# A change to a kernel

A Trainium2 kernel in raw Bass. Each change is traced through the code before it is run; then its result is given, and at the end why.

## The inputs

From the reference program:

~~~python
D_MODEL = 1024
BATCH = 1
SEQ = 512
DEPTH = 1
DEC_BATCH = 8
DEC_SEQ = 1
PAST_LEN = 2048
PAGE_SIZE = 128
H_A = 4
DK_A = 128
DV_A = 128
W_QK_A = H_A * DK_A
W_V_A = H_A * DV_A
C_CONV = 2 * W_QK_A + W_V_A
CONV_W = 4
CHUNK = 64
H_B = 8
HD_B = 64
W_B = H_B * HD_B
MOBA_BLOCK = 256
MOBA_TOPK = 3
Q_BLOCK = 64
ROPE_THETA = 500000.0
ROT_DIM = HD_B // 4
D_FF = 4 * D_MODEL
EPS = 1e-6
SPLIT_SIZES = (C_CONV, W_V_A, H_A, H_A, W_B, W_B, W_B, D_MODEL, D_MODEL)
N_IN = C_CONV + W_V_A + 2 * H_A + 3 * W_B + 2 * D_MODEL
F32 = jnp.float32
kernel_name = 'hybrid_gated_delta_moba_step'
_drawn_inputs = setup_inputs
def setup_inputs(seed: int = 0) -> dict:
    key = jax.random.key(seed)
    keys = jax.random.split(key, 20)
    n_pages = PAST_LEN // PAGE_SIZE
    n_pool = (DEC_BATCH * n_pages * 5) // 4
    def normal(k, shape, scale):
        return jax.random.normal(k, shape, F32) * scale
    def gain(k, shape):
        return 1.0 + normal(k, shape, 0.02)
    perm = jax.random.permutation(keys[4], n_pool)
    page_table = perm[:DEC_BATCH * n_pages].reshape(DEC_BATCH, n_pages).astype(jnp.int32)
    dt = jnp.exp(jax.random.uniform(keys[9], (DEPTH, H_A), F32, math.log(1e-3), math.log(1e-1)))
    return {
        'x_prompt': normal(keys[0], (BATCH, SEQ, D_MODEL), 1.0),
        'x_sample': normal(keys[1], (DEC_BATCH, DEC_SEQ, D_MODEL), 1.0),
        'cache_k': normal(keys[2], (DEPTH, n_pool, PAGE_SIZE, H_B, HD_B), 1.0),
        'cache_v': normal(keys[3], (DEPTH, n_pool, PAGE_SIZE, H_B, HD_B), 1.0),
        'page_table': page_table,
        'state_delta': normal(keys[5], (DEPTH, DEC_BATCH, H_A, DK_A, DV_A), 0.05),
        'state_conv': normal(keys[6], (DEPTH, DEC_BATCH, CONV_W - 1, C_CONV), 1.0),
        'norm1_w': gain(keys[7], (DEPTH, D_MODEL)),
        'w_in': normal(keys[8], (DEPTH, D_MODEL, N_IN), D_MODEL ** -0.5),
        'conv_w': normal(keys[10], (DEPTH, CONV_W, C_CONV), CONV_W ** -0.5),
        'a_log': jnp.log(jax.random.uniform(keys[11], (DEPTH, H_A), F32, 1.0, 16.0)),
        'dt_bias': dt + jnp.log(-jnp.expm1(-dt)),
        'delta_norm_w': gain(keys[12], (DEPTH, DV_A)),
        'w_proj_a': normal(keys[13], (DEPTH, W_V_A, D_MODEL), W_V_A ** -0.5),
        'w_proj_b': normal(keys[14], (DEPTH, W_B, D_MODEL), W_B ** -0.5),
        'w_out': normal(keys[15], (DEPTH, D_MODEL, D_MODEL), D_MODEL ** -0.5),
        'norm2_w': gain(keys[16], (DEPTH, D_MODEL)),
        'w_up': normal(keys[17], (DEPTH, D_MODEL, D_FF), D_MODEL ** -0.5),
        'w_down': normal(keys[18], (DEPTH, D_FF, D_MODEL), D_FF ** -0.5),
        'norm_f_w': gain(keys[19], (D_MODEL,)),
    }
def setup_inputs(seed=0):
    import zlib
    import numpy as np
    out = dict(_drawn_inputs(seed))
    spreads = {}
    factors = {'delta_norm_w': 65.478,
     'norm2_w': 9.353,
     'norm_f_w': 23.397,
     'cache_k': 4.447,
     'cache_v': 4.073}
    for name, (base, spread) in spreads.items():
        noise = np.random.default_rng([zlib.crc32(name.encode()), seed]).standard_normal(out[name].shape)
        drawn = base * np.exp(spread * noise) if base else spread * noise
        out[name] = jnp.asarray(drawn.astype(out[name].dtype))
    for name, factor in factors.items():
        out[name] = (out[name] * factor).astype(out[name].dtype)
    return out
~~~

## The kernel

This version passes the check below. Parts that the changes do not touch are left out, as marked.

~~~python
from contextlib import ExitStack
import numpy as np
import concourse.bass as bass
from concourse import mybir
ALU = mybir.AluOpType
ACT = mybir.ActivationFunctionType
AX = mybir.AxisListType
F32 = mybir.dt.float32
F32R = mybir.dt.float32r
I32 = mybir.dt.int32
U8 = mybir.dt.uint8
P = 128
DM = 1024
SEQ = 512
NS = 8
NT = SEQ + NS
KT = DM // P
PAST = 2048
PAGE = 128
NPAGE = PAST // PAGE
HA, DA = 4, 128
CC = 3 * HA * DA
CW = 4
HB, DB = 8, 64
# ... lines 25 to 30 left out
EPS = 1e-6
# ... lines 32 to 35 left out
NA = HB * SEQ // P
# ... lines 37 to 43 left out
U_GATE = N1
U_MERGE = U_GATE + 16
U_OUT = U_MERGE + 8
GATES_EARLY = 3
U_MLP = U_OUT + 8
NU = U_MLP + 64
# ... lines 50 to 55 stand in the diff
LAG = 4
TURN_AFTER = 3
VALUES = {"sums": 1, "decays": 1, "products": 1, "start": 1, "right": 1, "inverse_k": 1, "new_v": 1, "new_state": 1,
          "normalise": 1, "turn_out": 1}
def delta_order():
    slots = [[(stage, c) for c in range(p, NCH, 2) for stage in STAGES] for p in range(2)]
# ... lines 62 to 72 left out
R_N1, R_N2, R_CW, R_DN, R_N = 0, 8, 16, 64, 65
# ... lines 74 to 96 left out
class Link:
    def __init__(self, eng, sem):
        self.eng, self.sem, self.n = eng, sem, 0
    def __call__(self, ins):
        self.n = self.n + 1
        ins.then_inc(self.sem, 1)
        self.eng.wait_ge(self.sem, self.n)
def hybrid_step(nc, const_f, const_m, x_prompt, x_sample, cache_k, cache_v, page_table, state_delta, state_conv,
# ... lines 105 to 107 left out
    ht_dram = nc.dram_tensor("ht_dram", [P, KT, NT], F32, kind="Internal").ap()
    xp, xs = x_prompt[0], x_sample.rearrange("b s d -> (b s) d")
    ck = cache_k[0].rearrange("n l h d -> n l (h d)")
    cv = cache_v[0].rearrange("n l h d -> n l (h d)")
    with ExitStack() as ctx:
        pos = [16512]
        def at(name, shape, dt=F32, offset=None):
            size = int(np.prod(shape[1:])) * (1 if dt == U8 else 4)
            if offset is None:
                offset = pos[0]
                pos[0] += (size + 31) // 32 * 32
            return nc.alloc_sbuf_tensor_at(name, shape, dt, offset=offset)
# ... lines 120 to 123 left out
        w_high = at("w_high", [P, 2, KT, P], F32R)
        w_low = at("w_low", [P, 2, KT, P], F32R)
# ... lines 126 to 128 left out
        xh = at("xh", [P, KT, NT], F32R)
        xl = at("xl", [P, KT, NT], F32R)
        ht_at = pos[0]
        ht = at("ht", [P, KT, NT])
        gate_a = at("gate_a", [P, 8, NT], F32, ht_at)
        probt = at("probt", [P, 2, 512], F32, ht_at + 6 * NT * 4)
        cf = at("cf", [P, K_N])
        cm = at("cm", [P, 2, LEVELS, P], U8)
        fw = at("fw", [P, R_N])
# ... lines 138 to 140 left out
        ss = at("ss", [P, 8])
        rstd = at("rstd", [P, 8])
# ... lines 143 to 161 left out
        s1 = at("s1", [P, 64])
# ... lines 163 to 169 left out
        rb = at("rb", [P, NT])
# ... lines 171 to 184 left out
        junk = at("junk", [P, DM], F32, r2 + 16640)
        xn = at("xn", [P, 2, NT], F32, r2 + 16640 + 4096)
        r1 = pos[0]
        ring = at("ring", [P, 4, 2, WB], F32, r1)
        lg = at("lg", [P, NS, HB, NPAGE], F32, r1 + 16384)
        mtv = at("mtv", [P, 4, WB], F32, r1 + 20480)
        cmf = at("cmf", [P, 2, LEVELS, P], F32, r1 + 20480)
        vnew = at("vnew", [P, HA, DA], F32, r1 + 20480)
        st = at("st", [P, 2, HA, DA], F32, r1 + 22528)
        vb0 = at("vb0", [P, WB], F32, r1 + 26624)
# ... lines 195 to 200 stand in the diff
        mq = at("mq", [P, 2, NT], F32, r1 + 67712)
        pre = at("pre", [P, 2, 3 + SEQ], F32, r1 + 71872)
        cvr = at("cvr", [P, 2, SEQ], F32, r1 + 76000)
        scr = at("scr", [3 * NS, CC], F32, r1 + 71872)
        baf = at("baf", [8, NT], F32, r1 + 80128)
        qt = at("qt", [P, 4, SEQ], F32, r1 + 61568)
        kt = at("kt", [P, 4, SEQ], F32, r1 + 69760)
        prob = at("prob", [P, 2, 512], F32, r1 + 77952)
        d0 = r1 + 61568
# ... lines 210 to 224 left out
        sqh = at("sqh", [P, 2, NT], F32, r1 + 33280)
        ssum = at("ssum", [P, NT], F32, r1 + 37440)
        rel = at("rel", [P, 2, NT], F32, r1 + 39520)
        uu = at("uu", [P, 2, NT], F32, r1 + 43680)
        wf = at("wf", [P, DM], F32, r1 + 61568)
        yy = at("yy", [P, 2, DM], F32, r1 + 65664)
        assert r1 + 82208 <= 229376, r1 + 82208
        ps = ctx.enter_context(nc.psum_tensor("ps", [P, 8 * 512], F32))
        def bank(b, n=512, rows=P):
            return ps[0:rows, b * 512:b * 512 + n]
        def unit_ps(b):
            return ps[:, b * 1024 + 256:b * 1024 + 256 + NT]
        ident, ones = cf[:, K_ID:K_ID + P], cf[:, K_ONE:K_ONE + P]
        def sem(name):
            return ctx.enter_context(nc.semaphore(name))
# ... lines 240 to 255 stand in the diff
            qgt_out ktr_turned kt_out kk_sums an_ready qk_sums qkt_ready d_ready e_turned e_out lv_q0 lv_q1 lv_q_out0 lv_q_out1
            lv_e0 lv_e1 lv_e_out0 lv_e_out1 lv_d0 lv_d1 lv_d_out0 lv_d_out1 wt_sums wt_out vn_sums vn_new o_sums s_sums s_out osq_out on_ms on_root
            on_ready on_turned on_gated ona_h_out ona_l_out sm_t1 sm_outer sm_outer_out gate_out mix_ready
            mh_out ml_out h_out sq2_out ssum_ready hx_h hx_l rel_out relsq_out uu_ready uh_out ul_out yt_turned
# ... lines 260 to 271 stand in the diff
        once_at = {name: (engine, i) for engine, steps in once.items() for i, name in enumerate(steps)}
        once_done = dict.fromkeys(once, 0)
        def did(name):
            engine, i = once_at[name]
            assert once_done[engine] == i, name
            once_done[engine] += 1
            return once_sem[engine], 1
        def done(name):
            engine, i = once_at[name]
            return once_sem[engine], i + 1
        def w_source(u):
            def cut(w, row, col):
                return w[row:row + 512, col:col + P].rearrange("(k p) m -> p k m", p=P)
# ... lines 285 to 296 left out
        def load_unit(eng, u):
            if u >= 4:
                eng.wait_ge(S_lo, u - 3)
            for half, src in enumerate(w_source(u)):
                eng.dma_start(w_raw[:, u % 4, 4 * half:4 * half + 4, :], src).then_inc(w_landed[u % 4], 16)
        S_hi, S_lo = w_split_hi, w_split_lo
        def split_high(act, u, base=0):
            s = u % 4
            act.wait_ge(w_landed[s], 32 * (u // 4 + 1) + base * 8)
            if not isinstance(base, int) or base + u >= 2:
                act.wait_ge(unit_done, base + (u - 1))
            act.activation(w_high[:, u % 2], w_raw[:, s], ACT.Copy).then_inc(S_hi, 1)
        def split_low(dve, u, base=0):
            dve.wait_ge(S_hi, base + (u + 1))
            dve.tensor_tensor(w_low[:, u % 2], w_raw[:, u % 4], w_high[:, u % 2].bitcast(F32),
                              ALU.subtract).then_inc(S_lo, 1)
        def product(pe, u, out, rhs_h, rhs_l, ks=range(KT), before_k=None, first=0, whole=None):
            n, last = whole or len(ks), None
            for i, k in enumerate(ks):
                if before_k is not None:
                    before_k(i)
                for w, x in ((w_high, rhs_h), (w_high, rhs_l), (w_low, rhs_h)):
                    for a, b in ((0, 256), (256, NT)):
                        last = pe.matmul(out[:, a:b], w[:, u % 2, k, :], x[:, i, a:b],
                                         start=(first + i == 0 and w is w_high and x is rhs_h),
                                         stop=(first + i == n - 1 and w is w_low), skip_group_check=True)
# ... lines 323 to 328 stand in the diff
            return (GATES_EARLY - 1) * KT * (n + 1) // NA
        def low_done(i):
            return S["v_low_dve" if i % 2 else "v_low_pool"], i // 2 + 1
# ... lines 332 to 349 stand in the diff
            npool = cache_k.shape[1]
            def stream(cache, first, base, b=None):
                for r in range(8):
                    if b is not None:
                        taken, count = low_done(r + 4)
                        sp.wait_ge(taken, b * 4 + (count - 4))
                    elif r >= 4 or not first:
# ... lines 357 to 376 left out
            for u in range(U_GATE + 12, U_MLP):
                load_unit(sp, u)
                if u == U_GATE + 12:
                    sp.wait_ge(S["s_out"], NCH)
                    sp.dma_start(sd_prompt[0, 0].rearrange("h d e -> d h e"), st[:, NCH % 2]).then_inc(stored, 16)
                if u == U_MERGE + 4:
                    sp.wait_ge(S["sm_outer_out"], 8)
                    sp.dma_start(sd_sample[0].rearrange("b h d e -> d (b h) e"), state[:]).then_inc(stored, 16)
                if u >= U_OUT:
                    j = u - U_OUT
                    sp.wait_ge(S["mix_ready"], j + 1)
                    sp.dma_start(ht[:, j], ht_dram[:, j]).then_inc(ht_landed, 16)
# ... lines 389 to 399 left out
            sp.dma_start(wf[:], bc(norm_f_w.rearrange("(o n) -> o n", o=1), [P, DM])).then_inc(wf_landed, 16)
            for t in range(5):
                sp.wait_ge(S["y_out"], t + 1)
                if t < 4:
                    sp.dma_start(y_prompt[0, t * P:(t + 1) * P, :], yy[:, t % 2]).then_inc(stored, 16)
                else:
                    sp.dma_start(y_sample.rearrange("b s d -> (b s) d"), yy[0:NS, 0]).then_inc(stored, 16)
                if t < 3:
                    sp.wait_ge(stored, 16 * (4 + t))
            sp.wait_ge(stored, 16 * 8)
            sp.wait_ge(stored_kv, 16 * 4)
            sp.wait_ge(stored_cs, 16 * 2)
        @block.gpsimd
        def _(g):
            g.wait_ge(S["qb_out"], NS)
# ... lines 415 to 424 left out
            def values(n):
                for i in range(values_done[0], min(values_done[0] + n, GROUPS)):
                    if i % 2 == 0:
                        g.wait_ge(S["v_high_out"], i + 1)
                        g.tensor_tensor(v_low[:, i % 2], ring[:, i % 4].rearrange("p g c -> p (g c)"),
                                        v_high[:, i % 2].bitcast(F32), ALU.subtract).then_inc(S["v_low_pool"], 1)
                values_done[0] += n
            values(1)
            for stage, c in delta_order():
                values(VALUES.get(stage.rstrip("0123456789"), 0))
                if stage == "turn":
                    q, k, vv = (by_head(tm[:, c, i * 512:(i + 1) * 512]) for i in range(3))
                    if c == 0:
                        g.wait_ge(*done("gate_ready"))
# ... lines 439 to 445 left out
                    g.wait_ge(g_own, c + 1)
                    g.wait_ge(S["ktr_turned"], c + 1)
                    g.tensor_tensor(k, k, wide(ckb[:, c]), ALU.mult).then_inc(S["k_ready"], 1)
            values(GROUPS)
        @block.scalar
# ... lines 451 to 477 stand in the diff
                    act.wait_ge(*done("masks_out"))
                src = bank(4 + m % 2).rearrange("p (t c) -> p t c", t=4)
                dst = mtqk[:, :, m * P:(m + 1) * P] if m < 8 else mtv[:, :, (m - 8) * P:(m - 7) * P]
                A(dst, src, ACT.Copy).then_inc(S["mt_out"], 1)
            def conv_turned_out(j):
                act.wait_ge(S["tm_turned"], j + 1)
                A(tm[:, :, j * P:(j + 1) * P], bank(4 + j % 2).rearrange("p (t c) -> p t c", t=4), ACT.Copy)\
# ... lines 485 to 488 left out
            m_of = {u: (j if kind == "q" else 4 + j if kind == "k" else 8 + j)
                    for u, (kind, j, _) in enumerate(UNITS1) if kind in "qkv"}
            for u, (kind, j, _) in enumerate(UNITS1):
                if u + 5 < U_GATE + 4:
                    load_unit(act, u + 5)
                split_high(act, u + 2)
                act.wait_ge(unit_done, u + 1)
                if kind in "qkv":
# ... lines 497 to 503 stand in the diff
                        act.wait_ge(S["vn_out"], j + 1)
                elif kind == "ba":
                    A(baf[:], unit_ps(u % 2)[0:8, :], ACT.Copy).then_inc(unit_out, 1)
                elif kind == "c":
                    if j == 0:
                        act.wait_ge(*done("scr_out"))
                        act.wait_ge(*done("pre_zero"))
                    if j >= 2:
                        act.wait_ge(S["conv_out"], j - 1)
                    link(A(pre[:, j % 2, 3:3 + SEQ], unit_ps(u % 2)[:, 0:SEQ], ACT.Copy))
                    A(tail[:, j], unit_ps(u % 2)[:, SEQ - 3:NT], ACT.Copy).then_inc(unit_out, 1)
# ... lines 515 to 518 left out
                else:
                    A(zs[:, j], unit_ps(u % 2), ACT.Silu).then_inc(unit_out, 1)
                    if j == 0:
                        silu(11)
                        conv_turned_out(10)
                    if j == 1:
                        conv_turned_out(11)
                if u in (5, 6):
                    for b in range(4 * (u - 5), 4 * (u - 5) + 4):
                        act.wait_ge(S["qb_sums"], b + 1)
# ... lines 529 to 534 stand in the diff
                        .then_inc(stored_kv, 16)
                    act.dma_start(k_sample[0].rearrange("b s h d -> (b s) (h d)"), mts[:, WB:2 * WB])\
                        .then_inc(stored_kv, 16)
                if u == 14:
                    A(beta[:], ba[:, :, 0:HA], ACT.Sigmoid).then_inc(*did("sig_out"))
                    link(A(alog[:], alog[:], ACT.Exp))
                    act.wait_ge(*done("sp_in"))
                    link(A(gt[:], gt[:], ACT.Exp, scale=-1.0))
                    A(gt[:], gt[:], ACT.Ln, bias=1.0).then_inc(*did("sp_out"))
                if u == 15:
                    act.wait_ge(S["mt_out"], 12)
                    act.wait_ge(S["mts_out"], 12)
                    act.dma_start(v_prompt[0, 0].rearrange("(t p) h d -> p t (h d)", p=P), mtv[:])\
                        .then_inc(stored_kv, 16)
                    act.dma_start(v_sample[0].rearrange("b s h d -> (b s) (h d)"), mts[:, 2 * WB:])\
                        .then_inc(stored_kv, 16)
            def gate(n):
# ... lines 552 to 554 left out
                act.wait_ge(unit_done, u + 1)
                if n not in (6, 7):
                    split_high(act, u + 2)
                if n == 0:
                    act.wait_ge(ht_kept, 16)
                A((gate_a if n < 8 else gate_b)[:, n % 8], gate_ps(n), ACT.Sigmoid).then_inc(S["gate_out"], 1)
            act.wait_ge(stored_kv, 64)
            act.wait_ge(*done("own_out"))
            for n in range(8):
                act.wait_ge(S["qk_turned"], n + 1)
                if n == 0:
                    act.wait_ge(S["conv_out"], 12)
                    act.wait_ge(*done("ba_out"))
# ... lines 568 to 571 left out
            def turned_probs(n):
# ... lines 573 to 576 left out
                A(probt[:, n % 2, 0:M], bank(2 + n % 2, M), ACT.Copy).then_inc(S["pt_out"], 1)
            def attention_high(c):
                act.wait_ge(S["att_pv"], HB * (c + 1))
                A(onb_h[:, :, c * P:(c + 1) * P], bank(4).rearrange("p (t c) -> p t c", t=4),
                  ACT.Copy).then_inc(S["onb_h_out"], 1)
            for n in range(NA):
# ... lines 583 to 587 left out
                A(prob[:, n % 2, 0:N], score_bank(n, N), ACT.Exp, bias=nbias[:, n % 3:n % 3 + 1],
                  accum_out=rs[:, n:n + 1]).then_inc(S["att_exp"], 1)
# ... lines 590 to 600 left out
            act.wait_ge(*done("tail_turned"))
# ... lines 602 to 699 left out
            A(s1[:], cvs[:, 0:8, :].rearrange("p t b -> p (t b)"), ACT.Square).then_inc(*did("sm_silu"))
            gate(8)
            act.wait_ge(*done("sm_ms"))
            A(s1[:], s1[:], ACT.Sqrt).then_inc(*did("sm_root"))
            A(s5[0:NS, 0:HA], gg[0:NS, 4, :], ACT.Exp).then_inc(*did("sm_bdin"))
# ... lines 705 to 708 left out
            A(knt[:], bank(5, DA, 32), ACT.Copy).then_inc(*did("sm_t1o"))
# ... lines 710 to 712 left out
            A(s1[:, 0:32], bank(4, 32), ACT.Square).then_inc(*did("sm_osq"))
            gate(14)
            act.wait_ge(*done("sm_oms"))
            A(s2[:, 0:32], s2[:, 0:32], ACT.Sqrt).then_inc(*did("sm_oroot"))
            act.wait_ge(*done("sm_on"))
            A(ona_h[:, :, SEQ:NT], s3[:, 0:32].rearrange("p (h b) -> p h b", h=HA), ACT.Copy).then_inc(*did("sm_oh"))
            act.wait_ge(*done("os_ready"))
            A(onb_h[:, :, SEQ:NT], s4[:, 0:32].rearrange("p (c b) -> p c b", c=4), ACT.Copy).then_inc(*did("os_h"))
            gate(15)
            for j in range(8):
                split_high(act, U_MERGE + j + 2)
                act.wait_ge(S["mix_ready"], j + 1)
                A(mh[:, j], mx_[:], ACT.Copy).then_inc(S["mh_out"], 1)
            for j in range(8):
# ... lines 727 to 730 left out
                A(sqh[:, j % 2], ht[:, j], ACT.Square).then_inc(S["sq2_out"], 1)
                A(xh[:, j], ht[:, j], ACT.Copy, scale=fw[:, R_N2 + j:R_N2 + j + 1]).then_inc(S["hx_h"], 1)
            def mlp(g, last=False):
                for i in range(16):
                    if 1 <= i <= 8:
                        act.wait_ge(S["uu_ready"], g * 8 + i)
                        A(mh[:, i - 1], uu[:, (i - 1) % 2], ACT.Copy).then_inc(S["uh_out"], 1)
                    if not (last and i >= 14):
                        split_high(act, U_MLP + i + 2, g * 16)
                    if i < 8:
                        act.wait_ge(unit_done, g * 16 + (U_MLP + i + 1))
                        A(rel[:, i % 2], unit_ps((U_MLP + i) % 2), ACT.Relu).then_inc(S["rel_out"], 1)
                        act.wait_ge(S["rel_out"], g * 8 + (i + 1))
                        A(rel[:, i % 2], rel[:, i % 2], ACT.Square).then_inc(S["relsq_out"], 1)
# ... lines 745 to 747 left out
            for t in range(5):
                n = P if t < 4 else NS
                act.wait_ge(S["yt_turned"], t + 1)
                A(rel[:].rearrange("p a n -> p (a n)")[0:n, 0:DM], ps[0:n, (t % 4) * 1024:(t % 4) * 1024 + DM],
                  ACT.Square, accum_out=ss[0:n, t:t + 1]).then_inc(S["y_sq"], 1)
                act.wait_ge(S["y_ms"], t + 1)
                A(rstd[0:n, t:t + 1], ss[0:n, t:t + 1], ACT.Sqrt).then_inc(S["y_root"], 1)
        @block.vector
        def _(v):
# ... lines 757 to 798 stand in the diff
            def reduce_keys(n0, n):
                for i in range(n0, n0 + n):
                    b, r = divmod(i, 8)
                    v.wait_ge(S["k_prod"], i + 1)
                    v.tensor_reduce(lg[:, b, :, 2 * r:2 * r + 2].rearrange("p h g -> p g h"),
                                    ring[:, i % 4].rearrange("p g (h d) -> p g h d", d=DB), AX.X, ALU.add)\
                        .then_inc(S["k_red"], 1)
            rope = cf[:, K_ROPE:].rearrange("p (t c) -> p t c", t=5)
# ... lines 807 to 820 left out
            def conv(j):
                u = 13 + j
                v.wait_ge(unit_out, u + 1)
# ... lines 824 to 830 left out
                STT(c, x[:, 3:3 + SEQ], w[3], c, ALU.mult, ALU.add).then_inc(S["conv_out"], 1)
            n_red = 0
            for u, (kind, j, _) in enumerate(UNITS1):
# ... lines 834 to 836 left out
                if u > 0 and UNITS1[u - 1][0] in "qkv":
                    m = (u - 1) - (1 if u - 1 > 4 else 0)
                    v.wait_ge(S["mq_turned"], m + 1)
                    v.tensor_copy(mts[:, m * P:(m + 1) * P], bank(6, P, NS)).then_inc(S["mts_out"], 1)
                if u == 4:
                    v.wait_ge(S["mts_out"], 4)
                    sample_rotate(0).then_inc(*did("rope_q"))
                if u == 5:
                    v.wait_ge(*done("ba_turned"))
                    link(v.tensor_copy(ba[:, 0:4, :], bank(7, 32).rearrange("p (t c) -> p t c", t=4)))
                    v.tensor_copy(ba[0:NS, 4, :], bank(7, 40, NS)[:, 32:40]).then_inc(*did("ba_out"))
                if u == 10:
                    v.wait_ge(S["mts_out"], 8)
                    v.wait_ge(*done("rope_q"))
                    sample_rotate(WB).then_inc(S["rope_k"], 1)
                    v.wait_ge(S["mt_out"], 8)
                    x = mtqk[:].rearrange("p t (h d) -> p t h d", d=DB)
                    tmp = [cvr[:, 0].rearrange("p (t c) -> p t c", t=4), cvr[:, 1].rearrange("p (t c) -> p t c", t=4)]
                    for half in range(2):
# ... lines 856 to 861 left out
                        if half:
                            ins.then_inc(S["rope_k"], 1)
# ... lines 864 to 1188 left out
            for j in range(8):
# ... lines 1190 to 1197 left out
                TT(mx_[:], sga[:], sgb[:], ALU.add).then_inc(S["mix_ready"], 1)
# ... lines 1199 to 1201 left out
                TT(ml[:, j], mx_[:], mh[:, j].bitcast(F32), ALU.subtract).then_inc(S["ml_out"], 1)
                v.wait_ge(S["ml_out"], j + 1)
            for j in range(8):
                v.wait_ge(unit_done, U_OUT + j + 1)
                v.wait_ge(ht_landed, 16 * (j + 1))
                TT(ht[:, j], unit_ps((U_OUT + j) % 2), ht[:, j], ALU.add).then_inc(S["h_out"], 1)
                split_low(v, U_OUT + j + 2)
                v.wait_ge(S["sq2_out"], j + 1)
                if j == 0:
                    v.wait_ge(stored, 48)
                    v.tensor_copy(ssum[:], sqh[:, 0]).then_inc(S["ssum_ready"], 1)
                else:
                    v.wait_ge(S["ssum_ready"], j)
                    TT(ssum[:], ssum[:], sqh[:, j % 2], ALU.add).then_inc(S["ssum_ready"], 1)
# ... lines 1216 to 1220 left out
            v.reciprocal(rb[:], rb[:]).then_inc(*did("inv_ready"))
            v.wait_ge(*done("inv_ready"))
            def mlp(g, last=False):
                for i in range(16):
# ... lines 1225 to 1228 left out
                    if i >= 8:
                        j = i - 8
                        v.wait_ge(unit_done, g * 16 + (U_MLP + i + 1))
                        TT(ht[:, j], unit_ps((U_MLP + i) % 2), ht[:, j], ALU.add).then_inc(S["h_out"], 1)
                    if not (last and i >= 14):
                        split_low(v, U_MLP + i + 2, g * 16)
                    if i < 8:
                        v.wait_ge(S["relsq_out"], g * 8 + (i + 1))
                        TT(uu[:, i % 2], rel[:, i % 2], rb[:], ALU.mult).then_inc(S["uu_ready"], 1)
# ... lines 1238 to 1241 left out
            v.wait_ge(wf_landed, 16)
            for t in range(5):
                n = P if t < 4 else NS
                v.wait_ge(S["y_sq"], t + 1)
                TS(ss[0:n, t:t + 1], ss[0:n, t:t + 1], 1.0 / DM, EPS, ALU.mult, ALU.add).then_inc(S["y_ms"], 1)
                v.wait_ge(S["y_root"], t + 1)
                link(v.reciprocal(rstd[0:n, t:t + 1], rstd[0:n, t:t + 1]))
                if t >= 2:
                    v.wait_ge(stored, 16 * (2 + t))
                STT(yy[0:n, t % 2], ps[0:n, (t % 4) * 1024:(t % 4) * 1024 + DM], rstd[0:n, t:t + 1], wf[0:n, :],
                    ALU.mult, ALU.mult).then_inc(S["y_out"], 1)
        @block.tensor
        def _(pe):
            mm, tr = pe.matmul, pe.transpose
            def turn4(dst_bank, srcs, n=P):
                for i, s in enumerate(srcs):
# ... lines 1258 to 1285 stand in the diff
                if m >= 2:
# ... lines 1287 to 1293 stand in the diff
                turn4(4 + m % 2, [mq[:, m % 2, t * P:(t + 1) * P] for t in range(4)])
                tr(bank(6, P, NS), mq[:, m % 2, SEQ:NT], ident).then_inc(S["mq_turned"], 1)
            def turn_conv(j):
                pe.wait_ge(S["silu_out"], j + 1)
                if j >= 2:
                    pe.wait_ge(S["tm_out"], j - 1)
                else:
                    pe.wait_ge(S["mt_out"], 12)
                turn4(4 + j % 2, [cvr[:, j % 2, t * P:(t + 1) * P] for t in range(4)]).then_inc(S["tm_turned"], 1)
            for u, (kind, j, _) in enumerate(UNITS1):
                pe.wait_ge(S_lo, u + 1)
# ... lines 1305 to 1317 stand in the diff
                    last.then_inc(*did("ba_turned"))
                    pe.wait_ge(*done("rope_q"))
                if u in (5, 6):
                    for b in range(4 * (u - 5), 4 * (u - 5) + 4):
                        if b == 0:
                            pe.wait_ge(S["mt_out"], 4)
                            pe.wait_ge(S["mts_out"], 4)
                        if b == 3:
                            pe.wait_ge(*done("ba_out"))
                        if b >= 4:
                            pe.wait_ge(S["qb_out"], b - 3)
                        mm(bank(4 + b % 4), bc(cf[0:NS, K_ID + b:K_ID + b + 1], [NS, P]), mts[:, 0:WB],
                           start=True, stop=True).then_inc(S["qb_sums"], 1)
# ... lines 1331 to 1336 left out
            def gate(n, first=0, last=KT):
# ... lines 1338 to 1346 left out
                if last == KT:
                    end.then_inc(unit_done, 1)
            pe.wait_ge(unit_out, N1)
            pe.wait_ge(S["rope_k"], 2)
# ... lines 1351 to 1374 left out
            def pv_prompt(n):
# ... lines 1376 to 1382 left out
                for t in range(q_t + 1):
                    last = mm(bank(4)[rows, (h // 2) * P:(h // 2 + 1) * P], mtv[:, t, h * DB:(h + 1) * DB],
                              probt[:, n % 2, t * P:(t + 1) * P], start=(t == 0), stop=(t == q_t),
                              skip_group_check=True)
# ... lines 1387 to 1428 left out
            mm(bank(6, 128)[:, 64:128], cf[0:NS, K_ONE:K_ONE + P], s2[0:NS, :], start=True, stop=True,
               skip_group_check=True).then_inc(*did("den_sums"))
# ... lines 1431 to 1444 left out
            def values(n):
                for g in range(values_done[0], min(values_done[0] + n, GROUPS)):
# ... lines 1447 to 1453 left out
                    for i in range(2):
                        first = (b * NPAGE + 2 * r + i) * 2 * HB
# ... lines 1456 to 1470 left out
            for stage, c in delta_order():
# ... lines 1472 to 1474 left out
                def part(i):
# ... lines 1476 to 1554 left out
            for b in range(NS):
                for h in range(HA):
                    n = b * HA + h
                    last = mm(bank(7)[:, n:n + 1], state[:, n], s6[:, n:n + 1], start=True, stop=True,
                              skip_group_check=True)
# ... lines 1560 to 1574 left out
            for b in range(NS):
                for h in range(HA):
                    n = b * HA + h
                    last = mm(bank(4)[:, n:n + 1], state[:, n], cvs[:, h, b:b + 1], start=True, stop=True,
                              skip_group_check=True)
# ... lines 1580 to 1595 left out
            for j in range(8):
# ... lines 1597 to 1602 left out
                product(pe, u, unit_ps(u % 2), mh, ml,
                        before_k=(lambda k: pe.wait_ge(S["ml_out"], k + 1)) if j == 0 else None).then_inc(unit_done, 1)
# ... lines 1605 to 1626 left out
            for t in range(5):
# ... lines 1628 to 1630 left out
                for k in range(KT):
                    col = (t % 4) * 1024 + k * P
# ... lines 1633 to 1639 left out
def kernel(**inputs):
# ... lines 1641 to 1643 left out
    const_f, const_m = constants()
# ... lines 1645 to 1655 left out
~~~

## The check

Each version is built for the chip and then run in the instruction-level simulator with its race detector on. The run must end, and the outputs must be finite and agree with the reference within bounds. A version can fail by a data race, a semaphore race, a deadlock, NaN or inf, wrong values, a read of memory that it has not written, or a refusal by the build. The simulator fills memory that was never written with NaN and refuses most reads of bytes that still belong to an earlier tile.

## Change 1, to the kernel above

~~~diff
--- before.py
+++ after.py
@@ -50,6 +50,8 @@
 K_ID, K_ONE, K_TRI, K_CAUS, K_STRICT, K_INCT, K_LT8, K_ROPE = 0, 128, 256, 384, 512, 640, 768, 832
 K_N = K_ROPE + 5 * ROT
 LEVELS = 7
+TILES = (4, 0, 1, 2, 3)
+SPLIT_ORDER = (0, 2, 1, 3, 4, 6, 5, 7)
 STAGES = (["sums", "decays", "turn", "products", "start"]
           + [f"{part}{lv}" for lv in range(1, LEVELS) for part in ("left", "right")]
           + ["inverse_k", "new_v", "new_state", "normalise", "turn_out", "keep_out"])
@@ -195,6 +197,7 @@
         tm = at("tm", [P, NCH, CC], F32, r1 + 28672)
         xin = at("xin", [P, 5, DM], F32, r1 + 28672)
         wr = at("wr", [R_N, P], F32, r1 + 28672 + 20480)
+        yn = at("yn", [P, 5, DM], F32, r1 + 28672 + 20480 + 512)
         state = at("state", [P, NS * HA, DA], F32, r1 + 36864)
         zs = at("zs", [P, 4, NT], F32, r1 + 53248)
         mts = at("mts", [NS, 3 * WB], F32, r1 + 61568)
@@ -240,16 +243,16 @@
         def bc(ap, shape):
             return ap.broadcast_to(shape)
         (c_landed, x_landed0, x_landed1, x_landed2, x_landed3, x_landed4, pt_landed, st_landed, stored, stored_kv,
-         stored_cs, wf_landed, ht_kept, ht_landed, id_landed) = [sem(n) for n in (
+         stored_cs, wf_landed, ht_kept, ht_landed, id_landed, wr_landed) = [sem(n) for n in (
             "c_landed", "x_landed0", "x_landed1", "x_landed2", "x_landed3", "x_landed4", "pt_landed", "st_landed",
-            "stored", "stored_kv", "stored_cs", "wf_landed", "ht_kept", "ht_landed", "id_landed")]
+            "stored", "stored_kv", "stored_cs", "wf_landed", "ht_kept", "ht_landed", "id_landed", "wr_landed")]
         x_landed = [x_landed0, x_landed1, x_landed2, x_landed3, x_landed4]
         w_landed = [sem(f"w_landed{i}") for i in range(4)]
         kv_landed = [sem(f"kv_landed{i}") for i in range(4)]
         a_own, v_own, g_own = sem("a_own"), sem("v_own"), sem("g_own")
         w_split_hi, w_split_lo, unit_done = sem("w_split_hi"), sem("w_split_lo"), sem("unit_done")
         unit_out = sem("unit_out")
-        names = """x_squares ms_ready xt_turned ht_out xn_ready xh_out xl_out mq_turned mt_out mts_out vn_out qb_sums qb_out rope_k
+        names = """x_squares eps_set x_roots y_ready y_turned ht_turned ht_out xn_ready xh_out xl_out mq_turned mt_out mts_out vn_out qb_sums qb_out rope_k
             k_prod k_red conv_out silu_out tm_turned tm_out qk_turned qk_out att_sums att_max att_exp pt_turned
             pt_out att_pv onb_h_out onb_l_out sel_turned pv_done sq_out sq_red gu_ready gb_sums
             dec_in dec_n dec_t gl_in gl_out q_scaled qg_scaled k_scaled k_ready q_turned qt_out qg_turned
@@ -260,12 +263,12 @@
             y_sq y_ms y_root y_out v_scaled vb_masked vb_turned vb_out diag_out v_high_out v_low_pool v_low_dve""".split()
         S = {n: sem(n) for n in names}
         once = {
-            "vector": """rstd_ready fw_out scr_out masks_out pre_zero rope_q ba_out own_out sp_in gate_ready sel_red bias_ready
+            "vector": """fw_out scr_out masks_out pre_zero rope_q ba_out own_out sp_in gate_ready sel_red bias_ready
                 lg_biased row_sums den_out gc_out ssr_in wz_low row_head sm_conv sm_ms sm_bd sm_decay sm_dlt sm_bdo
                 sm_oms sm_on os_ready os_l inv_ready""".split(),
-            "scalar": """root_ready rb_out sig_out sp_out tail_out lg_exp own_exp egc_out ssr_out wz_high wz_end sm_silu sm_root sm_bdin
+            "scalar": """sig_out sp_out tail_out lg_exp own_exp egc_out ssr_out wz_high wz_end sm_silu sm_root sm_bdin
                 sm_t1o sm_osq sm_oroot sm_oh os_h""".split(),
-            "tensor": """fw_turned rb_sums scr_turned ba_turned tail_turned sel2_turned bias_sums den_sums gc_sums sm_sums
+            "tensor": """fw_turned scr_turned ba_turned tail_turned sel2_turned bias_sums den_sums gc_sums sm_sums
                 sm_bsums sm_kv sm_o sm_osum ss_sums""".split(),
         }
         once_sem = {engine: sem(f"{engine}_steps") for engine in once}
@@ -323,6 +326,13 @@
             return last
         def score_bank(n, cols=512):
             return bank((0, 1, 5)[n % 3], cols)
+        def turned_half(k, half):
+            first = 2048 * (1 - half) + 256 * k
+            return ps[:, first:first + 256]
+        def token_half(ap, half):
+            return ap[:, 256 * half:256 * half + 256]
+        def mix_ps(u):
+            return unit_ps(u % 2 if u else 3)
         def gate_ps(n):
             return unit_ps(3 if n < GATES_EARLY else (U_GATE + n) % 2)
         def gate_share(n):
@@ -332,18 +342,19 @@
         block = ctx.enter_context(nc.Block())
         @block.sync
         def _(sp):
-            sp.dma_start(cf[:], const_f).then_inc(id_landed, 16)
+            sp.dma_start(cf[:, 0:P], const_f[:, 0:P]).then_inc(id_landed, 16)
+            sp.dma_start(xin[0:NS, 4, :], xs).then_inc(x_landed[4], 16)
             for t in range(4):
                 sp.dma_start(xin[:, t, :], xp[t * P:(t + 1) * P, :]).then_inc(x_landed[t], 16)
-            sp.dma_start(xin[0:NS, 4, :], xs).then_inc(x_landed[4], 16)
-            sp.dma_start(wr[R_N1:R_N1 + 8, :], norm1_w[0].rearrange("(t p) -> t p", p=P)).then_inc(c_landed, 16)
-            sp.dma_start(wr[R_N2:R_N2 + 8, :], norm2_w[0].rearrange("(t p) -> t p", p=P)).then_inc(c_landed, 16)
-            sp.dma_start(wr[R_CW:R_CW + 48, :], conv_w[0].rearrange("i (t p) -> (i t) p", p=P)).then_inc(c_landed, 16)
-            sp.dma_start(wr[R_DN:R_DN + 1, :], delta_norm_w).then_inc(c_landed, 16)
+            load_unit(sp, 0)
+            load_unit(sp, 1)
+            sp.dma_start(cf[:, P:], const_f[:, P:]).then_inc(c_landed, 16)
             sp.dma_start(cmf[:], const_m.rearrange("p (a l c) -> p a l c", a=2, l=LEVELS)).then_inc(c_landed, 16)
             sp.dma_start(alog[:], bc(a_log, [P, HA])).then_inc(c_landed, 16)
             sp.dma_start(dtb[:], bc(dt_bias, [P, HA])).then_inc(c_landed, 16)
             sp.dma_start(scr[:], state_conv[0].rearrange("b i c -> (b i) c")).then_inc(c_landed, 16)
+            load_unit(sp, 2)
+            load_unit(sp, 3)
             sp.dma_start(pt[:], page_table.rearrange("b n -> (b n)").rearrange("(o n) -> o n", o=1)).then_inc(pt_landed, 16)
             sp.dma_start(sc_sample[0, :, 0:2, :], state_conv[0, :, 1:3, :]).then_inc(stored, 16)
             sp.wait_ge(pt_landed, 16)
@@ -451,27 +462,37 @@
         def _(act):
             A = act.activation
             link = Link(act, a_own)
-            for t in range(5):
+            act.dma_start(wr[R_N1:R_N1 + 8, :], norm1_w[0].rearrange("(t p) -> t p", p=P)).then_inc(wr_landed, 16)
+            act.dma_start(wr[R_N2:R_N2 + 8, :], norm2_w[0].rearrange("(t p) -> t p", p=P)).then_inc(wr_landed, 16)
+            act.dma_start(wr[R_CW:R_CW + 48, :], conv_w[0].rearrange("i (t p) -> (i t) p", p=P)).then_inc(wr_landed, 16)
+            act.dma_start(wr[R_DN:R_DN + 1, :], delta_norm_w).then_inc(wr_landed, 16)
+            act.wait_ge(S["eps_set"], 1)
+            A(s1[:, 0:1], ss[:, 5:6], ACT.Sqrt)
+            for i, t in enumerate(TILES):
                 n = P if t < 4 else NS
                 act.wait_ge(x_landed[t], 16)
-                if t == 0:
-                    act.wait_ge(S["ms_ready"], 1)
-                A(junk[0:n, :], xin[0:n, t, :], ACT.Square, accum_out=ss[0:n, t:t + 1]).then_inc(S["x_squares"], 1)
-                act.wait_ge(S["x_squares"], t + 1)
-                if t < 4:
-                    load_unit(act, t)
-            act.wait_ge(S["ms_ready"], 2)
-            A(rstd[:], ss[:], ACT.Sqrt).then_inc(*did("root_ready"))
-            act.wait_ge(*done("rb_sums"))
-            A(rb[:], unit_ps(3), ACT.Copy).then_inc(*did("rb_out"))
-            for k in range(KT):
-                act.wait_ge(S["xn_ready"], k + 1)
-                A(xh[:, k], xn[:, k % 2], ACT.Copy).then_inc(S["xh_out"], 1)
-                if k in (1, 2):
-                    split_high(act, k - 1)
+                A(junk[0:n, :], xin[0:n, t, :], ACT.Square, scale=DM ** -0.5, accum_out=ss[0:n, t:t + 1])\
+                    .then_inc(S["x_squares"], 1)
+                act.wait_ge(S["x_squares"], i + 1)
+                A(rstd[0:n, t:t + 1], ss[0:n, t:t + 1], ACT.Sqrt, bias=ss[0:n, 5:6]).then_inc(S["x_roots"], 1)
+            act.wait_ge(S["xn_ready"], 1)
+            A(xh[:, :, SEQ:NT], xn[:, 0, 0:KT * NS].rearrange("p (k b) -> p k b", k=KT), ACT.Copy)\
+                .then_inc(S["xh_out"], 1)
+            split_high(act, 0)
+            for half in range(2):
+                act.wait_ge(S["y_turned"], 3 + 2 * half)
+                for i, k in enumerate(SPLIT_ORDER):
+                    act.wait_ge(S["xl_out"], KT * half + max(i, 1))
+                    A(token_half(xh[:, k], half), turned_half(k, half), ACT.Copy,
+                      scale=fw[:, R_N1 + k:R_N1 + k + 1]).then_inc(S["xh_out"], 1)
+            split_high(act, 1)
             load_unit(act, 4)
-            act.wait_ge(S["ht_out"], KT)
-            act.dma_start(ht_dram, ht[:]).then_inc(ht_kept, 16)
+            def kept_raw(i):
+                t, part = divmod(i, 2)
+                n = P if t < 4 else NS
+                act.wait_ge(S["ht_turned"], i + 1)
+                A(ht[:, 4 * part:4 * part + 4, t * P:t * P + n],
+                  bank(7).rearrange("p (k c) -> p k c", k=4)[:, :, 0:n], ACT.Copy).then_inc(S["ht_out"], 1)
             def turned_out(m):
                 act.wait_ge(S["mq_turned"], m + 1)
                 if m == 8:
@@ -497,7 +518,7 @@
                     m = m_of[u]
                     if m >= 2:
                         act.wait_ge(S["mq_turned"], m - 1)
-                    A(mq[:, m % 2], unit_ps(u % 2), ACT.Copy).then_inc(unit_out, 1)
+                    A(mq[:, m % 2], mix_ps(u), ACT.Copy).then_inc(unit_out, 1)
                     if kind == "v":
                         act.wait_ge(unit_out, u + 1)
                         A(vnew_s[:, j], mq[:, m % 2, SEQ:NT], ACT.Copy).then_inc(S["vn_out"], 1)
@@ -529,6 +550,12 @@
                         A(qb[:, b], bank(4 + b % 4), ACT.Copy).then_inc(S["qb_out"], 1)
                 if u - 1 in m_of:
                     turned_out(m_of[u - 1])
+                if u < 5:
+                    kept_raw(2 * u)
+                    kept_raw(2 * u + 1)
+                if u == 4:
+                    act.wait_ge(S["ht_out"], 10)
+                    act.dma_start(ht_dram, ht[:]).then_inc(ht_kept, 16)
                 if u == 11:
                     act.wait_ge(S["rope_k"], 2)
                     act.dma_start(k_prompt[0, 0].rearrange("(t p) h d -> p t (h d)", p=P), mtqk[:, :, WB:])\
@@ -757,42 +784,41 @@
             link = Link(v, v_own)
             TT, TS, STT = v.tensor_tensor, v.tensor_scalar, v.scalar_tensor_tensor
             link(v.memset(ba[:], 0.0))
-            v.memset(ss[:], 1.0).then_inc(S["ms_ready"], 1)
-            for k in range(KT):
-                v.wait_ge(S["xt_turned"], k + 1)
-                v.tensor_copy(ht[:, k], unit_ps(k % 3)).then_inc(S["ht_out"], 1)
-            v.wait_ge(S["ms_ready"], 1)
-            v.wait_ge(S["x_squares"], 5)
-            TS(ss[:], ss[:], 1.0 / DM, EPS, ALU.mult, ALU.add).then_inc(S["ms_ready"], 1)
-            v.wait_ge(*done("root_ready"))
-            v.reciprocal(rstd[:], rstd[:]).then_inc(*did("rstd_ready"))
-            v.wait_ge(*done("fw_turned"))
-            v.tensor_copy(fw[:], ps[:, 1024:1024 + R_N]).then_inc(*did("fw_out"))
-            v.wait_ge(*done("fw_out"))
-            v.wait_ge(*done("rb_out"))
-            for k in range(KT + 1):
-                if k < KT:
-                    v.wait_ge(S["ht_out"], k + 1)
-                    if k >= 2:
-                        v.wait_ge(S["xl_out"], k - 1)
-                        v.wait_ge(S["xh_out"], k - 1)
-                    STT(xn[:, k % 2], ht[:, k], fw[:, R_N1 + k:R_N1 + k + 1], rb[:], ALU.mult, ALU.mult)\
+            v.memset(ss[:, 5:6], EPS).then_inc(S["eps_set"], 1)
+            for i, t in enumerate(TILES):
+                n = P if t < 4 else NS
+                v.wait_ge(S["x_roots"], i + 1)
+                link(v.reciprocal(rstd[0:n, t:t + 1], rstd[0:n, t:t + 1]))
+                TS(yn[0:n, t, :], xin[0:n, t, :], rstd[0:n, t:t + 1], None, ALU.mult).then_inc(S["y_ready"], 1)
+                if i == 1:
+                    v.wait_ge(*done("fw_turned"))
+                    v.tensor_copy(fw[:], ps[:, 1024:1024 + R_N]).then_inc(*did("fw_out"))
+                    v.wait_ge(*done("fw_out"))
+                    v.wait_ge(S["y_turned"], 1)
+                    TT(xn[:, 0, 0:KT * NS].rearrange("p (k b) -> p k b", k=KT),
+                       ps[:, 0:KT * NS].rearrange("p (k b) -> p k b", k=KT),
+                       bc(fw[:, R_N1:R_N1 + KT].rearrange("p (k o) -> p k o", o=1), [P, KT, NS]), ALU.mult)\
                         .then_inc(S["xn_ready"], 1)
-                if k > 0:
-                    v.wait_ge(S["xh_out"], k)
-                    TT(xl[:, k - 1], xn[:, (k - 1) % 2], xh[:, k - 1].bitcast(F32), ALU.subtract)\
-                        .then_inc(S["xl_out"], 1)
-                if k in (3, 4):
-                    split_low(v, k - 3)
+            v.wait_ge(S["xn_ready"], 1)
+            v.wait_ge(S["xh_out"], 1)
+            TT(xl[:, :, SEQ:NT], xn[:, 0, 0:KT * NS].rearrange("p (k b) -> p k b", k=KT),
+               xh[:, :, SEQ:NT].bitcast(F32), ALU.subtract).then_inc(S["xl_out"], 1)
+            split_low(v, 0)
+            for half in range(2):
+                for i, k in enumerate(SPLIT_ORDER):
+                    v.wait_ge(S["xh_out"], KT * half + i + 2)
+                    STT(token_half(xl[:, k], half), turned_half(k, half), fw[:, R_N1 + k:R_N1 + k + 1],
+                        token_half(xh[:, k], half).bitcast(F32), ALU.mult, ALU.subtract).then_inc(S["xl_out"], 1)
+            split_low(v, 1)
             v.wait_ge(*done("scr_turned"))
             for i in range(3):
                 ins = v.tensor_copy(xp4[:, :, :, i],
-                                    bank(6, 12 * 24).rearrange("p (t b i) -> p t b i", t=12, i=3)[:, :, :, i])
+                                    bank(5, 12 * 24).rearrange("p (t b i) -> p t b i", t=12, i=3)[:, :, :, i])
                 if i == 2:
                     ins.then_inc(*did("scr_out"))
                 else:
                     link(ins)
-            v.wait_ge(c_landed, 16 * 8)
+            v.wait_ge(c_landed, 16 * 5)
             v.tensor_copy(cm[:], cmf[:]).then_inc(*did("masks_out"))
             v.wait_ge(*done("scr_out"))
             v.memset(pre[:, :, 0:3], 0.0).then_inc(*did("pre_zero"))
@@ -1258,28 +1284,44 @@
                     last = tr(bank(dst_bank)[:, i * P:(i + 1) * P], s, ident)
                 return last
             pe.wait_ge(id_landed, 16)
-            for t in range(5):
-                pe.wait_ge(x_landed[t], 16)
-            for k in range(KT):
-                if k >= 3:
-                    pe.wait_ge(S["ht_out"], k - 2)
-                for t in range(5):
-                    n = P if t < 4 else NS
-                    last = tr(unit_ps(k % 3)[:, t * P:t * P + n], xin[0:n, t, k * P:(k + 1) * P], cf[0:n, K_ID:K_ID + n])
-                last.then_inc(S["xt_turned"], 1)
-            pe.wait_ge(S["ht_out"], KT)
-            pe.wait_ge(c_landed, 16 * 8)
-            tr(ps[:, 1024:1024 + R_N], wr[:], cf[0:R_N, K_ID:K_ID + R_N]).then_inc(*did("fw_turned"))
-            pe.wait_ge(*done("rstd_ready"))
-            for t in range(5):
+            for i, t in enumerate(TILES):
                 n = P if t < 4 else NS
-                last = mm(unit_ps(3)[:, t * P:t * P + n], bc(rstd[0:n, t:t + 1], [n, P]),
-                          cf[0:n, K_ID:K_ID + n], start=True, stop=True, skip_group_check=True)
-            last.then_inc(*did("rb_sums"))
-            pe.wait_ge(*done("rb_out"))
-            for t in range(12):
-                last = tr(bank(6)[:, t * 24:(t + 1) * 24], scr[:, t * P:(t + 1) * P], cf[0:24, K_ID:K_ID + 24])
-            last.then_inc(*did("scr_turned"))
+                pe.wait_ge(S["y_ready"], i + 1)
+                if t == 2:
+                    pe.wait_ge(S["xn_ready"], 1)
+                for k in range(KT):
+                    col = NS * k if t == 4 else 2048 * (1 - t // 2) + 256 * k + P * (t % 2)
+                    last = tr(ps[:, col:col + n], yn[0:n, t, k * P:(k + 1) * P], cf[0:n, K_ID:K_ID + n])
+                last.then_inc(S["y_turned"], 1)
+                if t == 4:
+                    pe.wait_ge(wr_landed, 16 * 4)
+                    tr(ps[:, 1024:1024 + R_N], wr[:], cf[0:R_N, K_ID:K_ID + R_N]).then_inc(*did("fw_turned"))
+            def turn_raw(i):
+                t, part = divmod(i, 2)
+                n = P if t < 4 else NS
+                if i:
+                    pe.wait_ge(S["ht_out"], i)
+                else:
+                    pe.wait_ge(unit_out, 1)
+                for k in range(4):
+                    last = tr(bank(7)[:, k * P:k * P + n], xin[0:n, t, (4 * part + k) * P:(4 * part + k + 1) * P],
+                              cf[0:n, K_ID:K_ID + n])
+                last.then_inc(S["ht_turned"], 1)
+            def first_unit():
+                pe.wait_ge(S["xl_out"], 1 + KT)
+                for half, (a, b) in enumerate(((0, 256), (256, NT))):
+                    for i, k in enumerate(SPLIT_ORDER):
+                        if half:
+                            pe.wait_ge(S["xl_out"], 1 + KT + i + 1)
+                        for w, x in ((w_high, xh), (w_high, xl), (w_low, xh)):
+                            last = mm(mix_ps(0)[:, a:b], w[:, 0, k, :], x[:, k, a:b],
+                                      start=(i == 0 and w is w_high and x is xh),
+                                      stop=(i == KT - 1 and w is w_low), skip_group_check=True)
+                last.then_inc(unit_done, 1)
+                pe.wait_ge(c_landed, 16 * 5)
+                for t in range(12):
+                    last = tr(bank(5)[:, t * 24:(t + 1) * 24], scr[:, t * P:(t + 1) * P], cf[0:24, K_ID:K_ID + 24])
+                last.then_inc(*did("scr_turned"))
             def turn_moba(m):
                 u = m if m < 4 else m + 1
                 pe.wait_ge(unit_out, u + 1)
@@ -1287,7 +1329,7 @@
                     pe.wait_ge(S["mt_out"], m - 1)
                 if m >= 1:
                     pe.wait_ge(S["mts_out"], m)
-                if m == 0:
+                if m == 1:
                     pe.wait_ge(*done("scr_out"))
                 if m == 4:
                     pe.wait_ge(S["qb_out"], NS)
@@ -1305,13 +1347,16 @@
                 if u >= 2:
                     pe.wait_ge(unit_out, u - 1)
                 if u == 0:
-                    pe.wait_ge(S["ht_out"], KT)
-                    product(pe, u, unit_ps(u % 2), xh, xl, before_k=lambda k: pe.wait_ge(S["xl_out"], k + 1))\
+                    first_unit()
+                elif u <= 5:
+                    product(pe, u, unit_ps(u % 2), xh, xl,
+                            before_k=lambda k: turn_raw(2 * u - 2 + k // 4) if k in (2, 6) else None)\
                         .then_inc(unit_done, 1)
                 else:
                     product(pe, u, unit_ps(u % 2), xh, xl).then_inc(unit_done, 1)
                 if u == 5:
                     pe.wait_ge(unit_out, 5)
+                    pe.wait_ge(S["ht_out"], 10)
                     for t in range(5):
                         n = P if t < 4 else NS
                         last = tr(bank(7)[0:n, 8 * t:8 * t + 8], baf[:, t * P:t * P + n], cf[0:8, K_ID:K_ID + 8])
~~~

### Trace

1. Hunks in order.
 - Constants `TILES` and `SPLIT_ORDER`.
 - New SBUF `yn` at r1+49664.
 - New semaphores `wr_landed`, `eps_set`, `x_roots`, `y_ready`, `y_turned`, `ht_turned`; `ms_ready`, `xt_turned` and four `once` names go.
 - Helpers `turned_half`, `token_half`, `mix_ps`.
 - SP: `cf` loaded in two parts, x tiles reordered, units 0 to 3 loaded here, `wr` moved away.
 - ACT: `wr` loads, per-tile roots, `xh` from PSUM halves, `kept_raw`, later `ht_dram` store.
 - Vector: `yn`, tail in `xn`, `xl` halves, `scr` read from bank 5, `c_landed` count 80.
 - PE: transposes of `yn`, `turn_raw`, `first_unit`, the `scr_out` wait moved to m==1, a bank 7 wait at u==5.

2. Space under `yn`. It is 5*1024*4 = 20480 bytes, so r1+49664 to r1+70144. `wr` ends at 49664, `xin` at 49152, and `scr` starts at 71872, so these are clear. It overlaps the tails of `tm` and `state`, `zs` (53248), `mts` (61568) and `mq` (67712 on).
 Who writes those first? ACT writes `mq` after `unit_done` 1, which PE raises after every `yn` transpose; matmuls complete in program order per the Trainium skill's TensorE page. `mts` is written after `mq_turned`, `zs` and `tm` later still. `state` shares bytes with the `tm` that the delta stage reads, so its load belongs after that; its lines are left out. Closed on the printed writers.

3. `xin` now lives through unit 5 (`turn_raw(9)`). It shares bytes with `tm`, whose first write is `conv_turned_out`, after a c unit (u >= 13) has been convolved and turned by PE. PE passed unit 5 long before. Closed.

4. Load counts. `c_landed` gets cf rest, cmf, alog, dtb and scr: 5*16 = 80, and both printed waits ask 80. `wr_landed` gets 4*16 = 64, as PE waits. `id_landed` now covers only cf columns 0 to 127; the early transposes use `K_ID` columns with at most 128, so they are covered. `K_ONE` and `K_ROPE` columns are read after Vector's or PE's wait for 80. Other waits on `c_landed`, if any, are in left-out lines.

5. Norm. Vector sets `ss[:, 5:6]` to EPS, ACT waits `eps_set`. Does dropping the memset of columns 0 to 4 expose unwritten memory? `accum_out=ss[0:n, t:t + 1]` writes column t, and the final norm reuses the same columns without clearing, so the output replaces. The root reads `ss[0:n]` after `x_squares` i+1. Scale 1/32 squared gives 1/1024, so the root is of mean + EPS. Vector reciprocates after `x_roots`, with `link` before the scalar is read; the Vector page's stale-scalar warning is met. For t=4 only 8 rows are used everywhere.
 The dummy `A(s1[:, 0:1], ...)` is overwritten much later. Closed.

6. PSUM during turning. Tile 4 goes to columns 8k, 0 to 63, bank 0. `fw` goes to 1024 to 1088, bank 2. Tiles 0 and 1 go to 2048+256k(+128), banks 4 to 7; tiles 2 and 3 to 256k(+128), banks 0 to 3. Vector reads banks 2 and 0 at i==1 while PE can write only banks 4 to 7, since tile 2 waits `xn_ready` 1, raised after both reads. `fw` itself is ordered for ACT through the same `xn_ready`. The tail multiply has a single PSUM input.

7. Do ACT and Vector meet in a bank in the halves? ACT at step i waits `xl_out >= 8*half + max(i, 1)`; with one increment for the tail, steps up to i-2 are finished, so only Vector step i-1 can overlap. `SPLIT_ORDER` gives banks 4,5,4,5,6,7,6,7 for half 0, and 0,1,0,1,2,3,2,3 for half 1: neighbours always differ. At half 1, i=0 the wait is 9, all of half 0. Vector's wait `8*half + i + 2` is tail plus i+1 copies. ACT's first wait for each half, `y_turned` 3 or 5, covers its tiles. The bank warning of the PSUM page is met.
 The arithmetic is `ps*fw - xh`, with one PSUM tensor input. Closed.

8. Start-up deadlock? Vector's tile loop needs `x_roots`, `fw_turned` and `y_turned` 1, none depending on `xh_out`. ACT then needs `xn_ready` 1, then unit 0 landed (SP, no wait for u < 4). Vector needs `xh_out` 1, then `S_hi` 1. In the halves they alternate. ACT's `split_high(act, 1)` follows, Vector's `split_low(v, 1)` after its halves. `load_unit(act, 4)` needs `S_lo` 1. Nothing circular.

9. `first_unit`. `mix_ps(0)` is columns 3328 to 3847: 3328 to 3583 in bank 6, 3584 to 3847 in bank 7, one piece per bank. It begins at `xl_out` 9, when half 0 in banks 4 to 7 has been read. The second piece waits 1+8+i+1, ending at 17, for k = `SPLIT_ORDER[i]`. Token columns 512 to 519 come from the tail. `start` falls on i==0 and `stop` on i==7 in each bank. ACT reads `mix_ps(u)` for u=0; other mq units still give `unit_ps(u % 2)`. Unit 1 writes banks 2 and 3, after 17 has been met.

10. `scr` goes into bank 5. Vector reads it before `scr_out`; `turn_moba(0)` uses banks 4 and 6, and m==1, the first in bank 5, waits `scr_out`. Is bank 6 free for m==0? It waits `unit_out` 1, so `mix_ps(0)` has been read. Closed.

11. Raw turns. In units 1 to 5, at k 2 and 6, `turn_raw(0)` to `(9)` write bank 7; products are in banks 0 to 3, so no zero region is shared. The first waits `unit_out` 1, later ones `ht_out` i. ACT at u runs `kept_raw(2u)` and `(2u+1)`.
 Can this lock? At u=0 ACT needs PE in unit 1, which needs only `S_lo` 2 and `ht_out` 0 and 1. At u=1, `split_high(act, 3)` waits `unit_done` 2, and unit 1 needs only the two copies of u=0. Middle u=2: turns 4 and 5 in unit 3 need `ht_out` 4 and 5, from ACT at u=1 and 2. Last u=4: turns 8 and 9 in unit 5 need `S_lo` 6, whose high half was made at u=3. ACT makes weights and `unit_out` before it blocks, and `turned_out(m_of[u-1])` also precedes. The `turn_moba` call sites are left out; its needs (among them `unit_out`, older `mt_out`, `mts_out`) are likely raised without a raw turn that PE has yet to issue.

12. `ht` gets ten writes covering k 0 to 7 and columns 0 to 519. ACT waits `ht_out` 10 before the store; `gate_a` still waits `ht_kept`. Bank 7 then takes `ba` after PE's `ht_out` 10. `rb` loses its early value, but later use takes it after a new computation whose first line is left out.

13. Bookkeeping: `did` order stays fw, scr, masks on Vector and fw_turned, scr_turned on PE. About 150 semaphores, of the 256 on the core, of which some are reserved. `TS(..., None, ALU.mult)` omits the second operator; a builder default is likely but not shown.

14. No fault was found. The riskiest access is ACT and Vector reading the same halves; `act.wait_ge(S["xl_out"], KT * half + max(i, 1))` with the bank-alternating order closes it. The forecast is a pass; the remaining doubt is in unseen lines.

Verdict before the run: it passes the check (chance of passing: 85 in 100).

### Result

The version passed the check. It also gave the right result on a Trainium2 chip.

## Why change 1 passed

A near version failed with a data race:

~~~text
PsumBankConflict: PSUM bank conflict (core 0): Activation READ(ps) and the earlier PE WRITE(ps) both use PSUM bank 7, partitions 0-31, and nothing orders them: the earlier instruction is PE instruction #406 and engine Activation is only synchronized with PE instructions through #389.
Prior Instruction I-5741 :  PE Matmult out=[dt.float32@ps_set+3616:[[4096, 8], [1, 8]]] in=[dt.float32@cf_62_set:[[912, 8], [1, 8]], dt.float32@baf_131_set+512:[[520, 8], [1, 8]]] start_tensor_calc=True stop_tensor_calc=True is_transpose=True tile_size=(32, 32) tile_position=(0, 0)  update:S[tensor_steps]++1
[cut]
~~~

From that version to this one (the hunks that bear on the fault; 6 others are left out):

~~~diff
--- before.py
+++ after.py
@@ -1355,4 +1357,5 @@
                 if u == 5:
                     pe.wait_ge(unit_out, 5)
+                    pe.wait_ge(S["ht_out"], 10)
                     for t in range(5):
                         n = P if t < 4 else NS
~~~

The break was closest at bank 7 in unit 5. ACT's `kept_raw(9)` reads `bank(7)`; PE then transposes `baf` into the same bank. PE's `pe.wait_ge(unit_out, 5)` does not order them: ACT raises that count with `A(baf[:], unit_ps(u % 2)[0:8, :], ACT.Copy).then_inc(unit_out, 1)` at u=4, before it runs `kept_raw(8)` and `kept_raw(9)`. The line `pe.wait_ge(S["ht_out"], 10)` holds PE until all ten copies are done.

The near version lacked that line. Its message names PE #406, a PE write at offset 3616 = 7*512 + 32. That is the t=4 `ba` transpose, 8 rows by 8 columns, so partitions 0-31. The Activation read is likely `kept_raw(9)`, since `turn_raw(9)` already waits `ht_out` 9.

The deciding rule is the Trainium skill's PSUM page, confirmed by the message: two engines may not be in one bank and quadrant unordered, even at other columns.

The six other hunks between the two versions are not printed, so nothing is said of them here.

In the kernel before the change the printed uses of bank 7 in unit 5 were the `ba` transposes, Vector's copies of them, and the `qb` product of b == 3 with ACT's copy of it, and that product waits `ba_out`; the raw turns brought the hazard in.

The trace in hindsight. Step 12 decided it: "Bank 7 then takes `ba` after PE's `ht_out` 10", although step 14 ranks another access as riskier.

Step 11 is false in two phrases. "needs only `S_lo` 2 and `ht_out` 0 and 1": turn 0 waits `unit_out` 1. "unit 1 needs only the two copies of u=0": it needs one, `ht_out` 1 from `kept_raw(0)`. The absence of a cycle still holds.

Steps 2, 4, 11 and 12 leaned on left-out lines (the `state` load, other `c_landed` waits, the `turn_moba` calls, the later `rb`), and step 13 guessed the default of the second operator. The simulator and chip passes settle those for this run.

To carry over. When a change gives a PSUM bank a new reader on another engine, check that the bank's next writer waits on a count that covers that read, not on a count the same engine raises earlier in its stream.
